# A change to a kernel

A Trainium2 kernel in raw Bass for eight cores. Each change is traced through the code before it is run; then its result is given, and at the end why.

## The inputs

From the reference program:

~~~python
D_MODEL = 2048
BATCH = 8
SEQ = 2048
DEPTH = 1
HEAD_DIM = 64
BLOCK = 128
SWA_WINDOW = 128
SWA_Q_HEADS = (D_MODEL // 2) // HEAD_DIM
SWA_KV_HEADS = max(1, SWA_Q_HEADS // 8)
SWA_GROUP = SWA_Q_HEADS // SWA_KV_HEADS
DIFF_V_DIM = 2 * HEAD_DIM
DIFF_HEADS = (D_MODEL // 2) // DIFF_V_DIM
D_FF = -(-(8 * D_MODEL) // (3 * 256)) * 256
PLE_DIM = 256
EPS = 1e-6
W_SWA_Q = SWA_Q_HEADS * HEAD_DIM
W_SWA_KV = SWA_KV_HEADS * HEAD_DIM
W_DIFF_QK = DIFF_HEADS * 2 * HEAD_DIM
W_DIFF_V = DIFF_HEADS * DIFF_V_DIM
IN_WIDTH = W_SWA_Q + 2 * W_SWA_KV + 2 * W_DIFF_QK + W_DIFF_V
SPLITS = tuple(int(c) for c in np.cumsum([W_SWA_Q, W_SWA_KV, W_SWA_KV, W_DIFF_QK, W_DIFF_QK]))
MIX_WIDTH = W_SWA_Q + W_DIFF_V
kernel_name = "hybrid_swa_sink_diff_attn_block"
def setup_inputs(seed: int = 0) -> dict:
    key = jax.random.key(seed)
    ks = jax.random.split(key, 24)
    f32 = jnp.float32
    def w(k, shape, fan_in):
        return jax.random.normal(k, shape, f32) * (fan_in ** -0.5)
    def gain(k, shape):
        return 1.0 + 0.01 * jax.random.normal(k, shape, f32)
    return {
        "x": jax.random.normal(ks[0], (BATCH, SEQ, D_MODEL), f32),
        "p": jax.random.normal(ks[1], (DEPTH, BATCH, SEQ, PLE_DIM), f32),
        "g_attn": gain(ks[2], (DEPTH, D_MODEL)),
        "w_in": w(ks[3], (DEPTH, D_MODEL, IN_WIDTH), D_MODEL),
        "qn_swa": gain(ks[4], (DEPTH, HEAD_DIM)),
        "kn_swa": gain(ks[5], (DEPTH, HEAD_DIM)),
        "sinks": jax.random.normal(ks[6], (DEPTH, SWA_Q_HEADS), f32),
        "qn_diff": gain(ks[7], (DEPTH, HEAD_DIM)),
        "kn_diff": gain(ks[8], (DEPTH, HEAD_DIM)),
        "lambda_q1": 0.1 * jax.random.normal(ks[9], (DEPTH, HEAD_DIM), f32),
        "lambda_k1": 0.1 * jax.random.normal(ks[10], (DEPTH, HEAD_DIM), f32),
        "lambda_q2": 0.1 * jax.random.normal(ks[11], (DEPTH, HEAD_DIM), f32),
        "lambda_k2": 0.1 * jax.random.normal(ks[12], (DEPTH, HEAD_DIM), f32),
        "g_sub": gain(ks[13], (DEPTH, DIFF_V_DIM)),
        "w_out": w(ks[14], (DEPTH, MIX_WIDTH, D_MODEL), MIX_WIDTH),
        "g_ffn": gain(ks[15], (DEPTH, D_MODEL)),
        "w_gate": w(ks[16], (DEPTH, D_MODEL, D_FF), D_MODEL),
        "w_up": w(ks[17], (DEPTH, D_MODEL, D_FF), D_MODEL),
        "w_down": w(ks[18], (DEPTH, D_FF, D_MODEL), D_FF),
        "g_ple": gain(ks[19], (DEPTH, D_MODEL)),
        "w_ple_gate": w(ks[20], (DEPTH, D_MODEL, D_MODEL), D_MODEL),
        "w_ple_proj": w(ks[21], (DEPTH, PLE_DIM, D_MODEL), PLE_DIM),
        "g_ple_out": gain(ks[22], (DEPTH, D_MODEL)),
    }
~~~

## The kernel

This version passes the check below. Parts that the changes do not touch are left out, as marked.

~~~python
import numpy as np
from contextlib import ExitStack
import concourse.bass as bass
import concourse.mybir as mybir
from concourse.bass_utils import run_bass_kernel_spmd
F32 = mybir.dt.float32
BF16 = mybir.dt.bfloat16
ALU = mybir.AluOpType
AF = mybir.ActivationFunctionType
AX = mybir.AxisListType
S = 2048
D = 2048
HT = S // 2
DFF = 5632
NF = DFF // 128
EPS = 1e-6
NEG = -30000.0
C_GATTN, C_GFFN, C_GPLE, C_GPO = 0, 16, 32, 48
C_QNS, C_KNS, C_QND, C_KND, C_GSUB = 64, 65, 66, 67, 68
C_SINK = 69
C_LQ1, C_LK1, C_LQ2, C_LK2 = 77, 141, 205, 269
C_SROW = 333
C_GSROW = 349
NCST = 480
class Once:
    def __init__(self, eng):
        self.eng = eng
        self.seen = {}
    def wait_ge(self, sem, v):
        if v > self.seen.get(sem.name, 0):
            self.eng.wait_ge(sem, v)
            self.seen[sem.name] = v
# ... lines 33 to 50 left out
    def step(self, *s):
        self.steps.append(s)
    def spend(self, ns):
        self.clk += ns
        self.settle()
    def settle(self, force=False):
        if self.busy:
            return
        self.busy = True
        while self.soon:
            i = min(range(len(self.soon)), key=lambda a: self.soon[a][0])
            if self.soon[i][0] > self.clk and not force:
                break
            self.soon.pop(i)[1]()
        self.busy = False
    def later(self, ns, fn):
        self.soon.append((self.clk + ns, fn))
    def rbank(self):
        b = self.ring % 3
        self.ring += 1
        return b
    def pbank(self):
        b = self.banks[self.nbank % len(self.banks)]
        self.nbank += 1
        return b
    def fill(self, ns):
        self.credit += ns
        while self.fil and self.credit > 0:
            t0 = self.clk
            c, fn = self.fil.pop(0)
            fn()
            self.spend(c)
            self.credit -= self.clk - t0
    def fill_all(self):
        self.credit = 0.0
        while self.fil:
            c, fn = self.fil.pop(0)
            fn()
            self.spend(c)
    def fill_cost(self):
        return sum(c for c, _ in self.fil) * 1.1
# ... lines 92 to 94 left out
        def mm(k):
            if k == 0:
                me['ch'] = len(self.qk)
                self.qk.append((wi, c0, tc, self.pbank(), dst))
            self.step('mm', me['ch'], k)
            if k == 15:
                self.step('square', me['ch'])
                self.later(800, split)
        def split():
            self.step('split', me['ch'])
            self.later(wait_ss, ss)
        def ss():
            self.step('ss', me['ch'], self.rbank())
            self.clk += 432
            self.later(900, lambda: self.step('fin', me['ch']))
        return [(216, lambda k=k: mm(k)) for k in range(16)]
    def v_chunk(self, wi, c0, ncol, tb0, dst):
        me = {}
        nt = 512 // ncol
        def mm(i, k):
            if i == 0 and k == 0:
                me['vc'] = len(self.vc)
                self.vc.append((wi, c0, ncol, tb0, self.pbank(), dst))
            self.step('vm', me['vc'], i, k)
            if i == nt - 1 and k == 15:
                self.step('vout', me['vc'])
        return [(ncol * 0.43, lambda i=i, k=k: mm(i, k)) for i in range(nt) for k in range(16)]
    def wload(self, wi):
        return [(0, lambda: self.step('wload', wi))] if wi < 17 else []
    def head_qk(self, h, wi):
        out = []
        for tc in range(4):
            out += self.qk_chunk(wi, 0, tc, ('dq', h))
            out += self.qk_chunk(wi, 128, tc, ('dk', h))
        return out + self.wload(wi + 3)
    def pair_v(self, pr, wi, half):
        out = []
        for j in range(half * 4, half * 4 + 4):
            out += self.v_chunk(wi, 0, 256, j * 2, ('dv', pr, j))
        return out + (self.wload(wi + 3) if half == 1 else [])
    def head_zero(self, s, then):
        for i in range(4):
            self.later(300 + 4500 * i, lambda i=i: self.step('zero', s, i))
        self.later(300 + 4500 * 4, then)
# ... lines 139 to 203 left out
        def front(n, par, kb):
            i = self.nsc
            self.nsc += 1
            self.step('lscore', i, g, n, par, kb, self.rbank())
            self.spend(216)
            self.fill(ratio * 216)
            return i
        def back(n, par, kb, i):
            self.step('lval', i, g, n, par, kb)
            self.spend(112)
            self.fill(ratio * 112)
            if kb == n:
                self.step('lout', i, g, n, par)
                if par == 1:
                    self.later(1100, lambda: tpose(n))
        def tpose(n):
            self.step('ltp', g, n, self.rbank())
            self.clk += 240
# ... lines 222 to 235 left out
        def front(c, m, j):
            n = 512 - max(0, j - 4 * c) * 128
            i = self.nsc
            self.nsc += 1
            self.step('score', i, h, c, m, j, self.rbank())
            self.spend(n * 0.42)
            self.fill(ratio * n * 0.42)
            return i
        def back(c, m, j, i):
            if j == 0:
                self.fill(bnd)
            self.step('val', i, h, c, m, j)
            n = 512 - max(0, j - 4 * c) * 128
            self.spend(n * 0.42)
            self.fill(ratio * n * 0.42)
            if j == 4 * c + 3:
                self.step('out', i, h, c, m)
                if m == 1:
                    self.later(4000, lambda: fin1(c))
        def fin1(c):
            self.step('orstd', h, c)
            self.later(1200, lambda: fin2(c))
        def fin2(c):
            self.step('onorm', h, c)
            self.later(3500, lambda: fin3(c))
        def fin3(c):
            self.step('tp', h, c, self.rbank())
            self.clk += 240
# ... lines 264 to 286 left out
def build_nc():
    nc = bass.Bass("TRN2", target_bir_lowering=False)
    dt_in = lambda n, s, d=F32: nc.dram_tensor(n, s, d, kind="ExternalInput").ap()
# ... lines 290 to 302 left out
    tb_c = dt_in("tb_c", [128, 256])
    outT = nc.dram_tensor("outT", [D, S], F32, kind="ExternalOutput").ap()
    hbuf = nc.dram_tensor("hbuf", [D, S], F32, kind="Internal").ap()
    ybuf = nc.dram_tensor("ybuf", [D, S], BF16, kind="Internal").ap()
    r3buf = nc.dram_tensor("r3buf", [128, S], F32, kind="Internal").ap()
    r1buf = nc.dram_tensor("r1buf", [128, HT], F32, kind="Internal").ap()
    accbuf = nc.dram_tensor("accbuf", [128, HT], F32, kind="Internal").ap()
    vbuf = nc.dram_tensor("vbuf", [D, HT], BF16, kind="Internal").ap()
    xv = xT.rearrange("(kc p) s -> p kc s", p=128)
    yv = ybuf.rearrange("(kc p) s -> p kc s", p=128)
    vbv = vbuf.rearrange("(kc p) s -> p kc s", p=128)
# ... lines 314 to 319 left out
    QK, VC = plan.qk, plan.vc
# ... lines 321 to 333 left out
    DVE_CASTS = min(i for i, c in enumerate(QK) if c[0] >= 8)
    ARENA_B = 204 * 1024
    with ExitStack() as st:
        T = lambda name, shape, dt: st.enter_context(nc.sbuf_tensor(name, shape, dt))
        sem = lambda name: st.enter_context(nc.semaphore(name))
# ... lines 339 to 342 left out
        ones_f = T("ones_f", [128, 128], F32)
# ... lines 344 to 347 left out
        psall = st.enter_context(nc.psum_tensor("psall", [128, 4096], F32))
        ps = [psall[:, i * 512:(i + 1) * 512] for i in range(8)]
        psb = [a.bitcast(BF16) for a in ps]
        def at(kb, shape, dt):
            esz = 2 if dt == BF16 else 4
            n = int(np.prod(shape[1:]))
            off = int(kb * 1024)
            assert off + n * esz <= ARENA_B
            v = arena[:, off // 2:(off + n * esz) // 2]
            if dt != BF16:
                v = v.bitcast(dt)
            if len(shape) == 3:
                v = v.rearrange("p (a b) -> p a b", a=shape[1], b=shape[2])
            return v
# ... lines 362 to 369 left out
        ebuf = [at(176 + i, [128, 512], BF16) for i in range(6)]
# ... lines 371 to 376 left out
        dq = [[at(88 + 16 * s_ + 4 * m, [128, S], BF16) for m in range(2)] for s_ in range(2)]
        dk = [[at(96 + 16 * s_ + 4 * m, [128, S], BF16) for m in range(2)] for s_ in range(2)]
# ... lines 379 to 418 left out
        h1 = [at(180 + 4 * i, [128, HT], F32) for i in range(3)]
        us = [at(192 + 2 * i, [128, HT], BF16) for i in range(2)]
        sqE = at(196, [128, HT], F32)
        acc2 = at(200, [128, HT], F32)
        uG = at(0, [128, 16, HT], BF16)
        u0p = at(100, [128, 16, HT], BF16)
        wpp = at(40, [128, 2, D], BF16)
        pTb = at(48, [128, 2, S], BF16)
        wp = [at(o, [128, 16, 256], BF16) for o in (32, 56, 64, 72)]
        r3 = at(156, [128, S], F32)
        r2 = [at(164, [128, HT], F32), acc2]
# ... lines 430 to 433 left out
        maskb = cb[:, 0:128]
        ident = cb[:, 128:256]
# ... lines 436 to 438 left out
        smc = lambda i: sm[:, i * 4:i * 4 + 4]
        def wide(ap, n):
            return bass.AP(ap.tensor, ap.offset, [list(ap.ap[0]), [1, 4], [0, n]])
        def O_of(h, m):
            b0 = (6, 4)[m] if h == 7 else 6
            return psall[:, b0 * 512:(b0 + 2) * 512].rearrange("p (a b) -> p a b", a=4, b=256), b0
        order = [(nb * 4 + n2, hf) for nb in range(4) for hf in (1, 0) for n2 in range(4)]
        H1C = [6, 5, 5]
        HTC = [11, 11, 10]
        NSTD = 3
        NBLK = NF
        RC = [15, 15, 14]
        WC = [11, 11, 10]
# ... lines 452 to 457 left out
        d_cst, d_cb, d_tbl, d_gram = sem("d_cst"), sem("d_cb"), sem("d_tbl"), sem("d_gram")
# ... lines 459 to 462 left out
        d_r3, d_r1, d_acc, d_v = sem("d_r3"), sem("d_r1"), sem("d_acc"), sem("d_v")
        d_h1, d_h1s, d_us = sems("d_h1_", 3), sems("d_h1s", 3), sems("d_us", 2)
        d_wp, d_pp = sems("d_wp", 4), sem("d_pp")
# ... lines 466 to 469 left out
        s_mm, s_sq, s_hia, s_hiv, s_lo = sem("s_mm"), sem("s_sq"), sem("s_hia"), sem("s_hiv"), sem("s_lo")
        s_ss, s_ln, s_rt, s_fin = sem("s_ss"), sem("s_ln"), sem("s_rt"), sem("s_fin")
        s_vm, s_vout = sem("s_vm"), sem("s_vout")
        s_sc, s_add, s_exp, s_mask, s_val = sem("s_sc"), sem("s_add"), sem("s_exp"), sem("s_mask"), sem("s_val")
        s_den, s_rec, s_oev = sem("s_den"), sem("s_rec"), sem("s_oev")
        s_ltp, s_yst = sem("s_ltp"), sem("s_yst")
        s_od, s_odq, s_osum, s_oln, s_ors = sem("s_od"), sem("s_odq"), sem("s_osum"), sem("s_oln"), sem("s_ors")
        s_odn, s_ytk, s_tp, s_ys = sem("s_odn"), sem("s_ytk"), sem("s_tp"), sem("s_ys")
        s_gm, s_ghi, s_glo, s_pm, s_pd, s_pss = sem("s_gm"), sem("s_ghi"), sem("s_glo"), sem("s_pm"), sem("s_pd"), sem("s_pss")
        s_rm, s_rl, s_rs = sem("s_rm"), sem("s_rl"), sem("s_rs")
# ... lines 480 to 483 left out
        s_wdh, s_dn, s_h1, s_v, s_esq, s_eacc, s_eaccv = (sem("s_wdh"), sem("s_dn"), sem("s_h1"), sem("s_v"), sem("s_esq"),
                                                          sem("s_eacc"), sem("s_eaccv"))
        s_pg, s_pp, s_sgs, s_sig, s_tt, s_tm, s_out = (sem("s_pg"), sem("s_pp"), sem("s_sgs"), sem("s_sig"), sem("s_tt"),
                                                       sem("s_tm"), sem("s_out"))
        def tensor(pe):
# ... lines 489 to 492 left out
            def steps(todo):
                nonlocal nst, nev
                for p in todo:
# ... lines 496 to 546 left out
                    elif kind == 'lval':
# ... lines 548 to 554 left out
                        for q in range(4):
                            mm = pe.matmul(ps[ob][:, q * 128:q * 128 + 65], lhsT=ebuf[i % 6][:, q * 128:q * 128 + 128],
                                           rhs=vag[g][:, kb, 0:65], start=q == 0 and kb == max(n - 1, 0), stop=kb == n,
                                           skip_group_check=True)
                        mm.then_inc(s_val, 1)
                        if kb == n:
                            nev += 1
                            free[ob] = (s_oev, nev)
                    elif kind == 'ltp':
                        g, n, b = p[1:]
                        w.wait_ge(*free[b])
                        w.wait_ge(d_cb, 16)
                        w.wait_ge(s_oev, g * 32 + n * 2 + 2)
                        for q in range(4):
# ... lines 569 to 571 left out
                    elif kind == 'score':
                        i, h, c, m, j, b = p[1:]
                        N = 512 - max(0, j - 4 * c) * 128
                        q0 = c * 512 + 512 - N
                        w.wait_ge(*free[b])
                        w.wait_ge(s_fin, ch_of[('dk', h), c] + 1)
                        w.wait_ge(d_aug[h % 2], 64 * (h // 2 + 1))
                        pe.matmul(ps[b][:, 0:N], lhsT=dk[h % 2][m][:, j * 128:j * 128 + 128], rhs=dq[h % 2][m][:, q0:q0 + N],
                                  start=True, stop=True).then_inc(s_sc, 1)
                        free[b] = (s_exp, i + 1)
                    elif kind == 'val':
                        i, h, c, m, j = p[1:]
                        jk = max(0, j - 4 * c)
                        O, ob = O_of(h, m)
                        V = vd[((h // 2) % 2) * 2 + h % 2]
                        if j == 0:
                            w.wait_ge(*free[ob])
                            w.wait_ge(*free[ob + 1])
                            w.wait_ge(s_vout, vc_of['dv', h // 2, 7] + 1)
                            w.wait_ge(s_vones, 2 + 2 * (h // 2 + 1))
                        if j >= 4 * c:
                            w.wait_ge(s_mask, (h * 4 + c) * 8 + m * 4 + j - 4 * c + 1)
                        else:
                            w.wait_ge(s_exp, i + 1)
                        for q in range(jk, 4):
                            mm = pe.matmul(O[:, q, 0:129], lhsT=ebuf[i % 6][:, (q - jk) * 128:(q - jk) * 128 + 128],
                                           rhs=V[:, j, 0:129], start=j == 0 and q % 2 == 0, stop=j == 4 * c + q,
                                           skip_group_check=True)
                        mm.then_inc(s_val, 1)
                        if j == 4 * c + 3:
                            nev += 1
# ... lines 603 to 664 left out
            def settle(b):
                w.wait_ge(*free[b])
# ... lines 667 to 687 left out
            def seven_block(hf, blk):
                sb, gi = sb_of(hf, blk), hf * 22 + blk // 2
                W, E = raw[blk % 3], ext[blk % 2]
                P, Q, X, Y = [4 * (blk % 2) + i for i in range(4)]
                def product(bank, weights, c0, k0, u, first, done):
                    for k in range(8):
                        mm = pe.matmul(ps[bank], lhsT=weights[:, k0 + k, c0:c0 + 128], rhs=u[:, k, :], start=first and k == 0,
                                       stop=done and k == 7, skip_group_check=True)
                    mm.then_inc(s_prod, 1)
# ... lines 697 to 713 left out
                free[Q] = (s_w, 2 * sb + 2)
                free[Y] = (s_c, 2 * sb + 1)
                free[X] = (s_c, 2 * sb + 2)
            for hf in range(2):
                for blk in range(NBLK):
                    if std(hf, blk):
                        plain_block(blk)
                    else:
                        seven_block(hf, blk)
                for n in range(16):
                    di = hf * 16 + n
                    bb = ((0, 1), (2, 3), (4, 5), (6, 7))[n % 4]
                    settle(bb[0])
                    settle(bb[1])
                    for f in range(NF):
                        q = 2 * n + f // 22
# ... lines 730 to 738 left out
                        if f == 21:
                            mm.then_inc(s_wdh, 1)
            for i, (n, hf) in enumerate(order):
                u = uG if hf == 1 else u0p
                gb, eb = ((0, 1), (2, 3)) if i % 2 == 0 else ((4, 5), (6, 7))
                wi = n // 2
                w.wait_ge(d_wp[wi % 4], 16 * (wi // 4 + 1))
                settle(gb[0])
                settle(gb[1])
                for k in range(16):
                    if hf == 1:
                        w.wait_ge(s_v, 16 + k + 1)
                    else:
                        w.wait_ge(d_v, 64)
                    for t in range(2):
                        mm = pe.matmul(ps[gb[t]], lhsT=wp[wi % 4][:, k, (n % 2) * 128:(n % 2) * 128 + 128],
                                       rhs=u[:, k, t * 512:t * 512 + 512], start=k == 0, stop=k == 15)
                        if k == 15:
                            mm.then_inc(s_pg, 1)
                            free[gb[t]] = (s_sgs, 2 * i + t + 1)
                if i == 0:
                    w.wait_ge(s_eaccv, 2)
                    w.wait_ge(d_acc, 32)
                    for j in range(4):
                        settle(4 + j)
                        pe.matmul(ps[4 + j], lhsT=ones_f[:], rhs=r2[j // 2][:, j % 2 * 512:j % 2 * 512 + 512], start=True,
                                  stop=True).then_inc(s_rm, 1)
                        free[4 + j] = (s_rl, j + 9)
                    w.wait_ge(d_pp, 32)
                settle(eb[0])
                settle(eb[1])
                for t in range(2):
                    for kc in range(2):
                        mm = pe.matmul(ps[eb[t]], lhsT=wpp[:, kc, n * 128:n * 128 + 128],
                                       rhs=pTb[:, kc, hf * HT + t * 512:hf * HT + t * 512 + 512], start=kc == 0, stop=kc == 1)
                    mm.then_inc(s_pp, 1)
                    free[eb[t]] = (s_tt, 2 * i + t + 1)
        def scalar(act):
            w = Once(act)
            w.wait_ge(s_lam, 2)
            act.activation(out=drv[:, 14:16], in_=drv[:, 12:14], func=AF.Exp).then_inc(s_lexp, 1)
            act.activation(out=est[:], in_=cst[:, C_SROW:C_SROW + 16], func=AF.Exp).then_inc(s_lexp, 1)
            def steps(todo):
                for p in todo:
# ... lines 783 to 835 left out
                    elif kind == 'score':
                        i, h, c, m, j, b = p[1:]
                        N = 512 - max(0, j - 4 * c) * 128
# ... lines 839 to 851 left out
            for n in range(16):
                for pr in range(2):
                    oi = 2 * n + pr
                    if oi == 1:
                        for i in range(4):
# ... lines 857 to 861 left out
                            w.wait_ge(s_rl, i + 1)
                            act.activation(out=r, in_=r, func=AF.Exp, scale=-0.5).then_inc(s_rs, 1)
                    gc = cst[:, C_GFFN + n:C_GFFN + n + 1]
                    w.wait_ge(s_h, 2 * oi + 2)
                    if pr == 0:
                        act.activation(out=uF[:, n, :], in_=ht[oi % 3], func=AF.Copy, scale=gc).then_inc(s_u, 1)
                    if n == 0:
                        act.activation(out=rall[:, pr * HT:(pr + 1) * HT], in_=ht[oi % 3], func=AF.Square).then_inc(s_hsq, 1)
# ... lines 870 to 875 left out
            for i in range(4):
                r = rall[:, i * 512:i * 512 + 512]
                w.wait_ge(s_rm, i + 5)
                act.activation(out=r, in_=ps[4 + i], func=AF.Ln, scale=1.0 / D, bias=EPS).then_inc(s_rl, 1)
                w.wait_ge(s_rl, i + 5)
                act.activation(out=r, in_=r, func=AF.Exp, scale=-0.5).then_inc(s_rs, 1)
            def copy_of(hf, blk, i, idx):
                sb = sb_of(hf, blk)
                w.wait_ge(s_prod, 7 * sb + idx)
                act.activation(out=set_of(hf, blk)[2][sb % 2][i], in_=ps[4 * (blk % 2) + i], func=AF.Copy).then_inc(s_snap, 1)
            for hf in range(2):
                for blk in range(NBLK):
                    gi, sb = hf * 22 + blk // 2, sb_of(hf, blk)
                    sl, up, sn = set_of(hf, blk)
# ... lines 890 to 898 left out
                    if hf == 1 and blk == 4:
                        for q in range(3):
                            w.wait_ge(d_h1s[q], 16 * H1C[q])
                        w.wait_ge(d_us[0], 128)
                        w.wait_ge(d_us[1], 128)
                        w.wait_ge(d_acc, 16)
                    w.wait_ge(s_w, 2 * sb - 2)
                    copy_of(hf, blk, 0, 1)
# ... lines 907 to 917 left out
                for n in range(16):
                    di = hf * 16 + n
                    gc = cst[:, C_GPLE + n:C_GPLE + n + 1]
                    w.wait_ge(s_h1, 2 * di + 2)
                    if hf == 0:
                        w.wait_ge(d_us[n % 2], 16 * (n // 2))
                        act.activation(out=us[n % 2], in_=h1[n % 3], func=AF.Copy, scale=gc).then_inc(s_v, 1)
                    else:
                        act.activation(out=uG[:, n, :], in_=h1[n % 3], func=AF.Copy, scale=gc).then_inc(s_v, 1)
                    if n == 0:
                        act.activation(out=acc2, in_=h1[0], func=AF.Square).then_inc(s_esq, 1)
                    else:
                        if n == 1:
                            w.wait_ge(s_eaccv, hf)
                        else:
                            w.wait_ge(s_eacc, hf * 14 + n - 1)
                        act.activation(out=sqE, in_=h1[n % 3], func=AF.Square).then_inc(s_esq, 1)
            for j in range(4):
                r = r2[j // 2][:, j % 2 * 512:j % 2 * 512 + 512]
                w.wait_ge(s_rm, j + 9)
                act.activation(out=r, in_=ps[4 + j], func=AF.Ln, scale=1.0 / D, bias=EPS).then_inc(s_rl, 1)
                w.wait_ge(s_rl, j + 9)
                act.activation(out=r, in_=r, func=AF.Exp, scale=-0.5).then_inc(s_rs, 1)
            for v in range(64):
                w.wait_ge(s_sgs, v + 1)
                act.activation(out=sg[v % 4], in_=sg[v % 4], func=AF.Sigmoid).then_inc(s_sig, 1)
        def vector(dve):
            w = Once(dve)
# ... lines 946 to 954 left out
            dve.tensor_tensor(out=lam_t[:, 64:128], in0=cst[:, C_LQ2:C_LQ2 + 64], in1=cst[:, C_LK2:C_LK2 + 64],
                              op=ALU.mult).then_inc(s_setup, 1)
            w.wait_ge(s_setup, 2)
            dve.reduce_sum(out=drv[:, 12:13], in_=lam_t[:, 0:64], axis=AX.X).then_inc(s_lam, 1)
            dve.reduce_sum(out=drv[:, 13:14], in_=lam_t[:, 64:128], axis=AX.X).then_inc(s_lam, 1)
            w.wait_ge(s_lexp, 1)
            dve.tensor_tensor(out=drv[:, 3:4], in0=drv[:, 15:16], in1=drv[:, 14:15], op=ALU.subtract).then_inc(s_setup, 1)
            w.wait_ge(s_setup, 3)
            dve.tensor_scalar(out=drv[:, 3:4], in0=drv[:, 3:4], scalar1=-0.2, scalar2=None, op0=ALU.add, op1=ALU.bypass)
            dve.tensor_scalar(out=gsr, in0=gsr, scalar1=0.8, scalar2=None, op0=ALU.mult, op1=ALU.bypass).then_inc(s_setup, 1)
            w.wait_ge(s_setup, 4)
            for g in range(2):
# ... lines 967 to 972 left out
            def steps(todo):
                nonlocal nev, nrec, nsd
                for p in todo:
# ... lines 976 to 1028 left out
                    elif kind == 'lscore':
                        i, g, n, par, kb, b = p[1:]
                        w.wait_ge(d_tbl, 16)
                        w.wait_ge(s_sc, i + 1)
                        w.wait_ge(s_exp, i - 2)
                        dve.tensor_tensor(out=ta[i % 3], in0=ps[b], in1=tbl[:, (0 if kb == n else 1) * 4 + g * 2 + par, :],
                                          op=ALU.add).then_inc(s_add, 1)
                    elif kind == 'lout':
                        i, g, n, par = p[1:]
                        O = ps[6 + par].rearrange("p (a b) -> p a b", a=4, b=128)
                        e0 = (g * 2 + par) * 4
                        d4, r4 = smc(nev % 4 * 2), smc(nev % 4 * 2 + 1)
                        w.wait_ge(s_val, i + 1)
                        dve.tensor_tensor(out=d4, in0=O[:, :, 64], in1=est[:, e0:e0 + 4], op=ALU.add).then_inc(s_den, 1)
                        w.wait_ge(s_den, nev + 1)
# ... lines 1044 to 1046 left out
                        dve.tensor_tensor(out=yk[n % 2].rearrange("p (a b c) -> p a b c", a=4, b=2, c=64)[:, :, par, :],
                                          in0=O[:, :, 0:64], in1=wide(r4, 64), op=ALU.mult).then_inc(s_oev, 1)
                        nev += 1
                    elif kind == 'score':
                        i, h, c, m, j, b = p[1:]
                        if j >= 4 * c:
                            e = ebuf[i % 6][:, 0:128]
                            w.wait_ge(d_cb, 16)
                            w.wait_ge(s_exp, i + 1)
                            dve.tensor_tensor(out=e, in0=e, in1=maskb, op=ALU.mult).then_inc(s_mask, 1)
                    elif kind == 'out':
                        i, h, c, m = p[1:]
                        o = h * 4 + c
                        O = O_of(h, m)[0]
                        r4 = smc(nev % 4 * 2)
                        w.wait_ge(s_val, i + 1)
                        dve.reciprocal(out=r4, in_=O[:, :, 128]).then_inc(s_rec, 1)
                        w.wait_ge(s_rec, nev + 1)
                        dst = atb[o % 2] if m == 0 else od[o % 2]
                        dve.tensor_tensor(out=dst, in0=O[:, :, 0:128], in1=wide(r4, 128), op=ALU.mult).then_inc(s_oev, 1)
                        nev += 1
                        if m == 1:
# ... lines 1069 to 1072 left out
                            w.wait_ge(d_yst[0], 64)
                            dve.tensor_tensor(out=sqd, in0=dst, in1=dst, op=ALU.mult).then_inc(s_odq, 1)
                            w.wait_ge(s_odq, o + 1)
                            dve.reduce_sum(out=smc(8 + o % 8), in_=sqd, axis=AX.X).then_inc(s_osum, 1)
                    elif kind == 'onorm':
                        o = p[1] * 4 + p[2]
# ... lines 1079 to 1125 left out
            def weight_sums(hf, blk):
                sb = sb_of(hf, blk)
                W, E = raw[blk % 3], ext[blk % 2]
# ... lines 1129 to 1163 left out
            def product(blk, gi, c, x, sil_no):
                f, t = 2 * (blk // 2) + c // 2, c % 2
                w.wait_ge(s_sil, 4 * gi + sil_no)
                dve.tensor_tensor(out=aT[:, f, t * 512:t * 512 + 512], in0=x, in1=set_of(gi // 22, blk)[0][c], op=ALU.mult).then_inc(s_a, 1)
            KN = {1: 0, 2: 1, 4: 2, 6: 3, 7: 4, 9: 5, 11: 6, 12: 7}
            KK = {0: (0, 1), 1: (2,), 2: (3, 4), 3: (5,), 4: (6, 7), 5: ()}
            for hf in range(2):
                for blk in range(NBLK):
                    gi, sb, up = hf * 22 + blk // 2, sb_of(hf, blk), blk % 2
                    sl, ut, sn = set_of(hf, blk)
                    B = [ps[4 * up + i] for i in range(4)]
# ... lines 1175 to 1259 left out
            def free_w(wi):
                kind, c = last_of_w[wi]
                w.wait_ge(s_mm if kind == 'qk' else s_vm, c + 1)
# ... lines 1263 to 1340 left out
            def load_raw(hf, blk):
                pool.dma_start(out=raw[blk % 3], in_=(w_gate, w_up)[blk % 2][blk // 2]).then_inc(d_raw[blk % 3], 16)
            def load_wd(q):
                pool.dma_start(out=wd[q % 3], in_=w_down[q // 2][:, q % 2 * 22:q % 2 * 22 + 22, :]).then_inc(d_wd[q % 3], 16)
            def block_done(hf, blk):
                if std(hf, blk):
                    w.wait_ge(s_std, 4 * blk + 4)
                else:
                    w.wait_ge(s_prod, 7 * sb_of(hf, blk) + 7)
# ... lines 1350 to 1414 left out
        def sync(sp):
            w = Once(sp)
            def load_x(i):
                tc, pc = i // 4, i % 4
                sp.dma_start(out=xpc[i % 6], in_=xv[:, pc * 4:(pc + 1) * 4, tc * 512:(tc + 1) * 512]).then_inc(d_x[i % 6], 16)
            def load_xc(oi):
                n, pr = oi // 2, oi % 2
                sp.dma_start(out=xc[oi % 4], in_=xT[n * 128:(n + 1) * 128, pr * HT:(pr + 1) * HT]).then_inc(d_xc[oi % 4], 16)
            def load_y(k0, k1):
                sp.dma_start(out=yT[:, k0:k1, :], in_=yv[:, k0:k1, :]).then_inc(d_yT[k0 // 14], 16)
# ... lines 1425 to 1477 left out
            for n in range(16):
                for pr in range(2):
# ... lines 1480 to 1486 left out
                    if oi == 3:
                        w.wait_ge(s_rs, 4)
                        sp.dma_start(out=r3buf, in_=rstd3).then_inc(d_r3, 16)
            def load_hr(hf, kk):
                for i in range(2):
                    k = kk + 8 * i
                    if hf == 0:
                        w.wait_ge(d_ht[2 * k % 3], 16 * (2 * k // 3 + 1))
                    sp.dma_start(out=hr[hf][kk % 2][i], in_=hbuf[k * 128:(k + 1) * 128, hf * HT:(hf + 1) * HT]).then_inc(d_hr[kk % 2], 16)
            for kk in range(8):
                if kk >= 2:
                    w.wait_ge(s_un, 4 * kk - 4)
                load_hr(0, kk)
                if kk == 1:
                    w.wait_ge(s_rs, 8)
                    sp.dma_start(out=r1buf, in_=rall[:, HT:S]).then_inc(d_r1, 16)
            def load_h3(i):
                n, hf = order[i]
                w.wait_ge(d_h1s[n % 3], 16 * (hf * H1C[n % 3] + n // 3 + 1))
                if hf == 0:
                    w.wait_ge(d_h1s[n % 3], 16 * H1C[n % 3])
                sp.dma_start(out=h3[i % 5], in_=hbuf[n * 128:(n + 1) * 128, hf * HT:(hf + 1) * HT]).then_inc(d_h3[i % 5], 16)
            for hf in range(2):
                def load_h1(n):
                    sp.dma_start(out=h1[n % 3], in_=hbuf[n * 128:(n + 1) * 128, hf * HT:(hf + 1) * HT]).then_inc(d_h1[n % 3], 16)
                for q in range(3):
                    w.wait_ge(d_ht[q], 16 * HTC[q])
# ... lines 1514 to 1518 left out
                if hf == 0:
                    w.wait_ge(d_r1, 16)
                    sp.dma_start(out=rs1, in_=r1buf).then_inc(d_r1, 16)
                else:
                    w.wait_ge(s_prod, 7 * sb_of(1, NBLK))
                    sp.dma_start(out=r3, in_=r3buf).then_inc(d_r3, 16)
                    sp.dma_start(out=r2[0], in_=accbuf).then_inc(d_acc, 16)
                for n in range(16):
                    di = hf * 16 + n
                    if n + 1 < 16:
                        if n >= 2:
                            w.wait_ge(d_h1s[(n + 1) % 3], 16 * (hf * H1C[(n + 1) % 3] + (n + 1) // 3))
                            w.wait_ge(s_esq, di - 1)
                        load_h1(n + 1)
                    if hf == 0 and n == 0:
                        load_hr(1, 0)
                    if hf == 0:
                        w.wait_ge(s_v, n + 1)
                        sp.dma_start(out=vbuf[n * 128:(n + 1) * 128, :], in_=us[n % 2]).then_inc(d_us[n % 2], 16)
                    w.wait_ge(s_h1, 2 * di + 2)
                    sp.dma_start(out=hbuf[n * 128:(n + 1) * 128, hf * HT:(hf + 1) * HT], in_=h1[n % 3]).then_inc(d_h1s[n % 3], 16)
                    if hf == 0 and n in (1, 2, 4, 6, 7, 9, 11):
                        kk = (1, 2, 4, 6, 7, 9, 11).index(n) + 1
# ... lines 1542 to 1547 left out
                if hf == 0:
                    w.wait_ge(s_eaccv, 1)
                    sp.dma_start(out=accbuf, in_=acc2).then_inc(d_acc, 16)
            w.wait_ge(s_dn, 64)
            for q in range(2):
                w.wait_ge(d_us[q], 128)
            for gk in range(4):
                sp.dma_start(out=u0p[:, gk * 4:(gk + 1) * 4, :], in_=vbv[:, gk * 4:(gk + 1) * 4, :]).then_inc(d_v, 16)
            for i, (n, hf) in enumerate(order):
                if i + 4 < 32:
                    w.wait_ge(s_out, 2 * i)
                    load_h3(i + 4)
                if i < 31:
                    w.wait_ge(s_out, 2 * i + 2)
                    sp.dma_start(out=outT[n * 128:(n + 1) * 128, hf * HT:(hf + 1) * HT], in_=o3[i % 4]).then_inc(d_o3[i % 4], 16)
                else:
                    for t in range(2):
# ... lines 1565 to 1576 left out
def _tables():
# ... lines 1578 to 1582 left out
    for kind in range(2):
        dist = (q - k) if kind == 0 else (q - k + 128.0)
        valid = (dist >= 0) & (dist < 128)
        for g in range(2):
            for par in range(2):
                for i in range(4):
                    H = 8 * g + 2 * i + par
# ... lines 1590 to 1596 left out
        aug[h, 1, 0] = 1.0
        aug[h, 1, 1] = -sl_d[h] * (t % 128)
        aug[h, 1, 2] = -sl_d[h] * 128.0 * ((t // 128) % 4)
    tb_c = np.concatenate([np.where(q - k >= 0, 1.0, 0.0), np.eye(128)], axis=1).astype(np.float32)
    return (tb_swa.reshape(128, 4096), aug.reshape(48, S), tb_c)
def _pack_consts(g_attn, g_ffn, g_ple, g_ple_out, qn_swa, kn_swa, qn_diff, kn_diff, g_sub, sinks, lq1, lk1, lq2, lk2):
    c = np.zeros((128, NCST), np.float32)
    c[:, C_GATTN:C_GATTN + 16] = g_attn.reshape(16, 128).T
    c[:, C_GFFN:C_GFFN + 16] = g_ffn.reshape(16, 128).T
    c[:, C_GPLE:C_GPLE + 16] = g_ple.reshape(16, 128).T
    c[:, C_GPO:C_GPO + 16] = g_ple_out.reshape(16, 128).T
    c[:, C_QNS] = np.tile(qn_swa, 2)
    c[:, C_KNS] = np.tile(kn_swa, 2)
    c[:, C_QND] = np.tile(qn_diff, 2)
    c[:, C_KND] = np.tile(kn_diff, 2)
    c[:, C_GSUB] = g_sub
    for g in range(2):
        for i in range(4):
            c[0:64, C_SINK + g * 4 + i] = sinks[8 * g + 2 * i]
            c[64:128, C_SINK + g * 4 + i] = sinks[8 * g + 2 * i + 1]
    for g in range(2):
        for par in range(2):
            for i in range(4):
                c[:, C_SROW + (g * 2 + par) * 4 + i] = sinks[8 * g + 2 * i + par]
    c[:, C_GSROW:C_GSROW + 128] = g_sub[None, :]
    c[:, C_LQ1:C_LQ1 + 64] = lq1[None, :]
    c[:, C_LK1:C_LK1 + 64] = lk1[None, :]
    c[:, C_LQ2:C_LQ2 + 64] = lq2[None, :]
    c[:, C_LK2:C_LK2 + 64] = lk2[None, :]
    return c
def _blocks(w, nc):
    k, n = w.shape
    return np.ascontiguousarray(w.reshape(k // 128, 128, n // nc, nc).transpose(2, 1, 0, 3))
def _w_in_cols():
    r = lambda a, n: list(range(a, a + n))
    cols = r(1024, 256) + r(0, 1024)
    qk = lambda h: r(1280 + h * 128, 128) + r(2304 + h * 128, 128)
    vv = lambda pr: r(3328 + pr * 256, 256)
    cols += vv(0) + qk(0) + vv(1) + qk(1) + qk(2) + vv(2) + qk(3) + qk(4) + vv(3) + qk(5) + qk(6) + qk(7)
    return np.asarray(cols)
# ... lines 1637 to 1645 left out
    tb_swa, aug, tb_c = _tables()
# ... lines 1647 to 1664 left out
~~~

## The check

Each version is built for the chip and then run in the instruction-level simulator with its race detector on. The run must end, and the outputs must be finite and agree with the reference within bounds. A version can fail by a data race, a semaphore race, a deadlock, NaN or inf, wrong values, a read of memory that it has not written, or a refusal by the build. The simulator fills memory that was never written with NaN and refuses most reads of bytes that still belong to an earlier tile.

## Change 1, to the kernel above

~~~diff
--- before.py
+++ after.py
@@ -307,7 +307,7 @@
     r3buf = nc.dram_tensor("r3buf", [128, S], F32, kind="Internal").ap()
     r1buf = nc.dram_tensor("r1buf", [128, HT], F32, kind="Internal").ap()
     accbuf = nc.dram_tensor("accbuf", [128, HT], F32, kind="Internal").ap()
-    vbuf = nc.dram_tensor("vbuf", [D, HT], BF16, kind="Internal").ap()
+    vbuf = nc.dram_tensor("vbuf", [D, S], BF16, kind="Internal").ap()
     xv = xT.rearrange("(kc p) s -> p kc s", p=128)
     yv = ybuf.rearrange("(kc p) s -> p kc s", p=128)
     vbv = vbuf.rearrange("(kc p) s -> p kc s", p=128)
@@ -420,8 +420,7 @@
         us = [at(192 + 2 * i, [128, HT], BF16) for i in range(2)]
         sqE = at(196, [128, HT], F32)
         acc2 = at(200, [128, HT], F32)
-        uG = at(0, [128, 16, HT], BF16)
-        u0p = at(100, [128, 16, HT], BF16)
+        uP = [at(o, [128, 16, HT], BF16) for o in (0, 100)]
         wpp = at(40, [128, 2, D], BF16)
         pTb = at(48, [128, 2, S], BF16)
         wp = [at(o, [128, 16, 256], BF16) for o in (32, 56, 64, 72)]
@@ -442,7 +441,7 @@
         def O_of(h, m):
             b0 = (6, 4)[m] if h == 7 else 6
             return psall[:, b0 * 512:(b0 + 2) * 512].rearrange("p (a b) -> p a b", a=4, b=256), b0
-        order = [(nb * 4 + n2, hf) for nb in range(4) for hf in (1, 0) for n2 in range(4)]
+        order = [(nb * 4 + n2, hf) for nb in range(4) for hf in (0, 1) for n2 in range(4)]
         H1C = [6, 5, 5]
         HTC = [11, 11, 10]
         NSTD = 3
@@ -470,7 +469,7 @@
         s_mm, s_sq, s_hia, s_hiv, s_lo = sem("s_mm"), sem("s_sq"), sem("s_hia"), sem("s_hiv"), sem("s_lo")
         s_ss, s_ln, s_rt, s_fin = sem("s_ss"), sem("s_ln"), sem("s_rt"), sem("s_fin")
         s_vm, s_vout = sem("s_vm"), sem("s_vout")
-        s_sc, s_add, s_exp, s_mask, s_val = sem("s_sc"), sem("s_add"), sem("s_exp"), sem("s_mask"), sem("s_val")
+        s_sc, s_add, s_exp, s_val = sem("s_sc"), sem("s_add"), sem("s_exp"), sem("s_val")
         s_den, s_rec, s_oev = sem("s_den"), sem("s_rec"), sem("s_oev")
         s_ltp, s_yst = sem("s_ltp"), sem("s_yst")
         s_od, s_odq, s_osum, s_oln, s_ors = sem("s_od"), sem("s_odq"), sem("s_osum"), sem("s_oln"), sem("s_ors")
@@ -576,8 +575,12 @@
                         w.wait_ge(*free[b])
                         w.wait_ge(s_fin, ch_of[('dk', h), c] + 1)
                         w.wait_ge(d_aug[h % 2], 64 * (h // 2 + 1))
-                        pe.matmul(ps[b][:, 0:N], lhsT=dk[h % 2][m][:, j * 128:j * 128 + 128], rhs=dq[h % 2][m][:, q0:q0 + N],
-                                  start=True, stop=True).then_inc(s_sc, 1)
+                        mm = pe.matmul(ps[b][:, 0:N], lhsT=dk[h % 2][m][:, j * 128:j * 128 + 128], rhs=dq[h % 2][m][:, q0:q0 + N],
+                                       start=True, stop=j < 4 * c, skip_group_check=True)
+                        if j >= 4 * c:
+                            w.wait_ge(d_cb, 16)
+                            mm = pe.matmul(ps[b][:, 0:128], lhsT=ident, rhs=maskb, start=False, stop=True, skip_group_check=True)
+                        mm.then_inc(s_sc, 1)
                         free[b] = (s_exp, i + 1)
                     elif kind == 'val':
                         i, h, c, m, j = p[1:]
@@ -589,10 +592,7 @@
                             w.wait_ge(*free[ob + 1])
                             w.wait_ge(s_vout, vc_of['dv', h // 2, 7] + 1)
                             w.wait_ge(s_vones, 2 + 2 * (h // 2 + 1))
-                        if j >= 4 * c:
-                            w.wait_ge(s_mask, (h * 4 + c) * 8 + m * 4 + j - 4 * c + 1)
-                        else:
-                            w.wait_ge(s_exp, i + 1)
+                        w.wait_ge(s_exp, i + 1)
                         for q in range(jk, 4):
                             mm = pe.matmul(O[:, q, 0:129], lhsT=ebuf[i % 6][:, (q - jk) * 128:(q - jk) * 128 + 128],
                                            rhs=V[:, j, 0:129], start=j == 0 and q % 2 == 0, stop=j == 4 * c + q,
@@ -714,6 +714,12 @@
                 free[Q] = (s_w, 2 * sb + 2)
                 free[Y] = (s_c, 2 * sb + 1)
                 free[X] = (s_c, 2 * sb + 2)
+            def v_sums(hf, b0):
+                for t in range(2):
+                    settle(b0 + t)
+                    pe.matmul(ps[b0 + t], lhsT=ones_f[:], rhs=r2[hf][:, t * 512:t * 512 + 512], start=True,
+                              stop=True).then_inc(s_rm, 1)
+                    free[b0 + t] = (s_rl, 2 * hf + t + 9)
             for hf in range(2):
                 for blk in range(NBLK):
                     if std(hf, blk):
@@ -723,6 +729,9 @@
                 for n in range(16):
                     di = hf * 16 + n
                     bb = ((0, 1), (2, 3), (4, 5), (6, 7))[n % 4]
+                    if hf == 1 and n == 8:
+                        w.wait_ge(d_acc, 32)
+                        v_sums(0, 4)
                     settle(bb[0])
                     settle(bb[1])
                     for f in range(NF):
@@ -739,32 +748,21 @@
                         if f == 21:
                             mm.then_inc(s_wdh, 1)
             for i, (n, hf) in enumerate(order):
-                u = uG if hf == 1 else u0p
+                u = uP[hf]
                 gb, eb = ((0, 1), (2, 3)) if i % 2 == 0 else ((4, 5), (6, 7))
                 wi = n // 2
                 w.wait_ge(d_wp[wi % 4], 16 * (wi // 4 + 1))
                 settle(gb[0])
                 settle(gb[1])
                 for k in range(16):
-                    if hf == 1:
-                        w.wait_ge(s_v, 16 + k + 1)
-                    else:
-                        w.wait_ge(d_v, 64)
+                    w.wait_ge(d_v, 64 * hf + 16 * (k // 4 + 1))
                     for t in range(2):
                         mm = pe.matmul(ps[gb[t]], lhsT=wp[wi % 4][:, k, (n % 2) * 128:(n % 2) * 128 + 128],
                                        rhs=u[:, k, t * 512:t * 512 + 512], start=k == 0, stop=k == 15)
                         if k == 15:
                             mm.then_inc(s_pg, 1)
                             free[gb[t]] = (s_sgs, 2 * i + t + 1)
-                if i == 0:
-                    w.wait_ge(s_eaccv, 2)
-                    w.wait_ge(d_acc, 32)
-                    for j in range(4):
-                        settle(4 + j)
-                        pe.matmul(ps[4 + j], lhsT=ones_f[:], rhs=r2[j // 2][:, j % 2 * 512:j % 2 * 512 + 512], start=True,
-                                  stop=True).then_inc(s_rm, 1)
-                        free[4 + j] = (s_rl, j + 9)
-                    w.wait_ge(d_pp, 32)
+                w.wait_ge(d_pp, 32)
                 settle(eb[0])
                 settle(eb[1])
                 for t in range(2):
@@ -773,6 +771,9 @@
                                        rhs=pTb[:, kc, hf * HT + t * 512:hf * HT + t * 512 + 512], start=kc == 0, stop=kc == 1)
                     mm.then_inc(s_pp, 1)
                     free[eb[t]] = (s_tt, 2 * i + t + 1)
+                if i == 0:
+                    w.wait_ge(s_eaccv, 2)
+                    v_sums(1, 6)
         def scalar(act):
             w = Once(act)
             w.wait_ge(s_lam, 2)
@@ -883,6 +884,13 @@
                 sb = sb_of(hf, blk)
                 w.wait_ge(s_prod, 7 * sb + idx)
                 act.activation(out=set_of(hf, blk)[2][sb % 2][i], in_=ps[4 * (blk % 2) + i], func=AF.Copy).then_inc(s_snap, 1)
+            def v_rstd(hf, b0):
+                for t in range(2):
+                    r = r2[hf][:, t * 512:t * 512 + 512]
+                    w.wait_ge(s_rm, 2 * hf + t + 9)
+                    act.activation(out=r, in_=ps[b0 + t], func=AF.Ln, scale=1.0 / D, bias=EPS).then_inc(s_rl, 1)
+                    w.wait_ge(s_rl, 2 * hf + t + 9)
+                    act.activation(out=r, in_=r, func=AF.Exp, scale=-0.5).then_inc(s_rs, 1)
             for hf in range(2):
                 for blk in range(NBLK):
                     gi, sb = hf * 22 + blk // 2, sb_of(hf, blk)
@@ -918,12 +926,11 @@
                 for n in range(16):
                     di = hf * 16 + n
                     gc = cst[:, C_GPLE + n:C_GPLE + n + 1]
+                    if hf == 1 and n == 8:
+                        v_rstd(0, 4)
                     w.wait_ge(s_h1, 2 * di + 2)
-                    if hf == 0:
-                        w.wait_ge(d_us[n % 2], 16 * (n // 2))
-                        act.activation(out=us[n % 2], in_=h1[n % 3], func=AF.Copy, scale=gc).then_inc(s_v, 1)
-                    else:
-                        act.activation(out=uG[:, n, :], in_=h1[n % 3], func=AF.Copy, scale=gc).then_inc(s_v, 1)
+                    w.wait_ge(d_us[n % 2], 16 * (hf * 8 + n // 2))
+                    act.activation(out=us[n % 2], in_=h1[n % 3], func=AF.Copy, scale=gc).then_inc(s_v, 1)
                     if n == 0:
                         act.activation(out=acc2, in_=h1[0], func=AF.Square).then_inc(s_esq, 1)
                     else:
@@ -932,13 +939,9 @@
                         else:
                             w.wait_ge(s_eacc, hf * 14 + n - 1)
                         act.activation(out=sqE, in_=h1[n % 3], func=AF.Square).then_inc(s_esq, 1)
-            for j in range(4):
-                r = r2[j // 2][:, j % 2 * 512:j % 2 * 512 + 512]
-                w.wait_ge(s_rm, j + 9)
-                act.activation(out=r, in_=ps[4 + j], func=AF.Ln, scale=1.0 / D, bias=EPS).then_inc(s_rl, 1)
-                w.wait_ge(s_rl, j + 9)
-                act.activation(out=r, in_=r, func=AF.Exp, scale=-0.5).then_inc(s_rs, 1)
             for v in range(64):
+                if v == 2:
+                    v_rstd(1, 6)
                 w.wait_ge(s_sgs, v + 1)
                 act.activation(out=sg[v % 4], in_=sg[v % 4], func=AF.Sigmoid).then_inc(s_sig, 1)
         def vector(dve):
@@ -1047,13 +1050,6 @@
                         dve.tensor_tensor(out=yk[n % 2].rearrange("p (a b c) -> p a b c", a=4, b=2, c=64)[:, :, par, :],
                                           in0=O[:, :, 0:64], in1=wide(r4, 64), op=ALU.mult).then_inc(s_oev, 1)
                         nev += 1
-                    elif kind == 'score':
-                        i, h, c, m, j, b = p[1:]
-                        if j >= 4 * c:
-                            e = ebuf[i % 6][:, 0:128]
-                            w.wait_ge(d_cb, 16)
-                            w.wait_ge(s_exp, i + 1)
-                            dve.tensor_tensor(out=e, in0=e, in1=maskb, op=ALU.mult).then_inc(s_mask, 1)
                     elif kind == 'out':
                         i, h, c, m = p[1:]
                         o = h * 4 + c
@@ -1506,6 +1502,11 @@
                 if hf == 0:
                     w.wait_ge(d_h1s[n % 3], 16 * H1C[n % 3])
                 sp.dma_start(out=h3[i % 5], in_=hbuf[n * 128:(n + 1) * 128, hf * HT:(hf + 1) * HT]).then_inc(d_h3[i % 5], 16)
+            def load_v(hf, gk):
+                for q in range(2):
+                    w.wait_ge(d_us[q], 128 * (hf + 1))
+                sp.dma_start(out=uP[hf][:, gk * 4:(gk + 1) * 4, :],
+                             in_=vbv[:, gk * 4:(gk + 1) * 4, hf * HT:(hf + 1) * HT]).then_inc(d_v, 16)
             for hf in range(2):
                 def load_h1(n):
                     sp.dma_start(out=h1[n % 3], in_=hbuf[n * 128:(n + 1) * 128, hf * HT:(hf + 1) * HT]).then_inc(d_h1[n % 3], 16)
@@ -1532,9 +1533,10 @@
                         load_h1(n + 1)
                     if hf == 0 and n == 0:
                         load_hr(1, 0)
-                    if hf == 0:
-                        w.wait_ge(s_v, n + 1)
-                        sp.dma_start(out=vbuf[n * 128:(n + 1) * 128, :], in_=us[n % 2]).then_inc(d_us[n % 2], 16)
+                    if hf == 1 and n in (2, 5, 8, 11):
+                        load_v(0, n // 3)
+                    w.wait_ge(s_v, di + 1)
+                    sp.dma_start(out=vbuf[n * 128:(n + 1) * 128, hf * HT:(hf + 1) * HT], in_=us[n % 2]).then_inc(d_us[n % 2], 16)
                     w.wait_ge(s_h1, 2 * di + 2)
                     sp.dma_start(out=hbuf[n * 128:(n + 1) * 128, hf * HT:(hf + 1) * HT], in_=h1[n % 3]).then_inc(d_h1s[n % 3], 16)
                     if hf == 0 and n in (1, 2, 4, 6, 7, 9, 11):
@@ -1549,10 +1551,8 @@
                     w.wait_ge(s_eaccv, 1)
                     sp.dma_start(out=accbuf, in_=acc2).then_inc(d_acc, 16)
             w.wait_ge(s_dn, 64)
-            for q in range(2):
-                w.wait_ge(d_us[q], 128)
             for gk in range(4):
-                sp.dma_start(out=u0p[:, gk * 4:(gk + 1) * 4, :], in_=vbv[:, gk * 4:(gk + 1) * 4, :]).then_inc(d_v, 16)
+                load_v(1, gk)
             for i, (n, hf) in enumerate(order):
                 if i + 4 < 32:
                     w.wait_ge(s_out, 2 * i)
@@ -1597,7 +1597,7 @@
         aug[h, 1, 0] = 1.0
         aug[h, 1, 1] = -sl_d[h] * (t % 128)
         aug[h, 1, 2] = -sl_d[h] * 128.0 * ((t // 128) % 4)
-    tb_c = np.concatenate([np.where(q - k >= 0, 1.0, 0.0), np.eye(128)], axis=1).astype(np.float32)
+    tb_c = np.concatenate([np.where(q - k >= 0, 0.0, NEG), np.eye(128)], axis=1).astype(np.float32)
     return (tb_swa.reshape(128, 4096), aug.reshape(48, S), tb_c)
 def _pack_consts(g_attn, g_ffn, g_ple, g_ple_out, qn_swa, kn_swa, qn_diff, kn_diff, g_sub, sinks, lq1, lk1, lq2, lk2):
     c = np.zeros((128, NCST), np.float32)
~~~

### Trace

1. The diff in order.
- `vbuf` grows from `[D, HT]` to `[D, S]`.
- `uG` (0 KB) and `u0p` (100 KB) become `uP[0]`, `uP[1]` at the same offsets.
- `order` takes hf 0 before hf 1.
- `s_mask` goes. PE adds an `ident`/`maskb` matmul into `ps[b][:, 0:128]` on diagonal blocks, `val` waits on `s_exp`, and the DVE multiply is removed. `tb_c` holds 0/NEG instead of 1/0.
- `v_sums`/`v_rstd` split the four last RMS sums: half 0 at hf 1, n 8 (banks 4, 5), half 1 after i 0 (banks 6, 7). They touch `s_rm`, `s_rl`, `s_rs`, `d_acc`.
- The PE wait before `uP` reads becomes `d_v >= 64 * hf + 16 * (k // 4 + 1)`. The `d_pp` wait now stands in every trip.
- ACT writes `us` in both halves. SP stores both halves to `vbuf` (`d_us`), and `load_v` reads them back (`d_v`), for half 0 at n = 2, 5, 8, 11 of hf 1.

2. Mask by matmul: does it add the right thing in the right columns? For c=1, j=5, N=384 and q0=640: columns 0:128 are queries 640..767 and the keys are 640..767, so this is the diagonal block. `lhsT=ident` gives ident.T @ maskb = maskb, with keys on partitions, the orientation in which the old multiply used it. The first matmul has start and covers 0:384; the second has no start, so it adds where the bits are set. The Trainium skill's PSUM page states that a matmul without `first_mm` adds where the bit is set, and the immediately preceding matmul set them. Both operands are the bf16 halves of `cb`. NEG is finite and its exponential underflows to 0.

3. Is `cb` there, and does each semaphore still add up? `w.wait_ge(d_cb, 16)` precedes the new matmul. Only `mm.then_inc(s_sc, 1)` on the last of the pair counts, so `s_sc` still rises by one per score. `val` waits `s_exp >= i + 1`, written by ACT from the summed bank. DVE no longer touches `ebuf`, so nothing else has to be awaited there. Any use of `s_mask` in omitted lines cannot be judged.

4. `v_sums(0, 4)` at hf 1, n 8: are banks 4 and 5 free, and are the counts right? n=6 used (4, 5); `settle` waits for its evacuation. Then `s_rm` goes 8 to 10 and `free[4] = (s_rl, 9)`, `free[5] = (s_rl, 10)`. ACT at n 8 waits `s_rm` 9, does Ln (`s_rl` 9), waits 9, Exp; then 10. PE's n=10 settles on `s_rl` 9 and 10. `d_acc >= 32` covers the accbuf store and the load into `r2[0]`, issued on SP before the n loop. ACT at n 8 needs only PE work that precedes n=8, and evacuating n=6 needs no ACT step beyond n 7. No cycle appears.

5. `v_sums(1, 6)`: it stands after the i=0 matmuls; `s_eaccv >= 2` guards `acc2`. `s_rm` reaches 12, and `free[6], free[7]` become `s_rl` 11 and 12. i=1 uses (4,5) and then (6,7), and settles on those. ACT does sigmoids v=0 and 1 first, needing `s_sgs` 2, whose DVE multiply should need only `r2[0]`. The DVE `s_rs` wait of that phase lies in omitted lines; were it 12 at i=0, ACT and DVE would lock. That cannot be decided from the printed lines.

6. `us` in half 1: is 192..196 KB free? ACT writes `us[0]` after `s_h1 >= 34`, which follows down-projection matmuls that read all of `aT`; whatever the product phase kept there was consumed to make `aT`. Reuse: n=2 waits `d_us[0] >= 16 * 9 = 144`, the half-1 n=0 store. n=15 waits 16*15=240 on `d_us[1]`. The last totals are 256 each, and `load_v(1, gk)` waits for 256.

7. `load_v(0, 0)` at n=2: can the wait `d_us >= 128` be met by half-1 stores instead of half-0 ones? The n=0 store of half 1 follows `s_v` 17, and ACT had itself waited for 128 before that. So 128 stood before any later increment could start, which closes the question. The destination 0..32 KB was read by PE products; SP waited `s_prod >= 7 * sb_of(1, NBLK)`. The gk indices 2//3, 5//3, 8//3, 11//3 are 0, 1, 2, 3.

8. `d_v`: which increments can meet each PE wait? All eight loads do `.then_inc(d_v, 16)` on one semaphore. SP issues loads 0..3 at n = 2, 5, 8, 11 and never waits on `d_v` between them; its other waits there (`s_h1`, `s_v`, `d_h1s`, `s_esq`) are on other semaphores. Loads 4..7 follow `s_dn >= 64`, again without a `d_v` wait. At i=0 PE waits 16 at k=0, 32 at k=4, 48 at k=8, 64 at k=12.

9. Does 16 imply that load 0 has landed? The Trainium skill's DMA page says that a DMA's increments come singly from up to 16 engines that finish independently, and that when two DMAs in flight share a semaphore a count can be filled by the later one's early completions. Completion is not FIFO for the issuing queue either. If both were in flight, eight increments from load 0 and eight from load 1 would satisfy 16, while part of rows 0..3 is still missing.

10. Could another event order load 0 before load 1 starts? PE, ACT and DVE wait on `d_v` nowhere in the hf 1 loop as printed, and `uP[0]` is first read at i=0. So no consumer's wait on `d_v` gates SP between loads. The long time between n=2 and n=5 would by itself be timing, not an order.

11. Does the old total of 64 still protect half 0 at k=12? Formerly the four loads were the only increments on `d_v`, so 64 meant all of them. Now `load_v(1, 0)` may be issued after `s_dn` 64 while PE is at i=0. If nothing required the first four to be complete, it can contribute to 64, and even that wait is ambiguous. For hf 1 (i=4), the waits 80, 96 and 112 are partial counts of loads 4..7, which SP issues back to back; only 128 is the total.

12. Rest: `load_h3` waits are correct per (n, hf) in either order; `d_pp` in each trip is elided after the first by `Once`; `vbuf` halves are disjoint columns, so half-1 stores do not touch what `load_v(0, ...)` reads.

13. Weighing. The masks, banks, `s_rl`/`s_rm` counts and `us` reuse hold. The certain fault on the printed lines is `d_v`: several DMAs, of which loads 4..7 are unordered, increment one semaphore while PE waits for intermediate values, first at i=0, k=0. It exists on every schedule as a missing order, whatever the simulated timing. An unordered read of `uP` is its consequence, and the unseen `s_rs` wait is only a possibility. The forecast is a semaphore race reported on `d_v`.

Verdict before the run: it fails with a semaphore race (chance of passing: 10 in 100).

### Result

The version failed with a semaphore race.

~~~text
SemaphoreRace: PE (I-18576) waits for semaphore $144 d_v >= 80, which can be met by SP (I-31932) (incremented it to 80) and also by SP (I-31935) (incremented it to 128): on hardware the wait may pass after either.
~~~

## Trying a fix

Step 11 found it. PE waits for `d_v >= 80`; the message names SP's increments to 80 and 128, two of the four `load_v(1, gk)` loads. A repair must make PE wait for full totals and keep half 1's increments behind half 0's 64.

~~~diff
--- before.py
+++ after.py
@@ -756,5 +756,5 @@
                 settle(gb[1])
                 for k in range(16):
-                    w.wait_ge(d_v, 64 * hf + 16 * (k // 4 + 1))
+                    w.wait_ge(d_v, 64 * (hf + 1))
                     for t in range(2):
                         mm = pe.matmul(ps[gb[t]], lhsT=wp[wi % 4][:, k, (n % 2) * 128:(n % 2) * 128 + 128],
@@ -1552,4 +1552,5 @@
                     sp.dma_start(out=accbuf, in_=acc2).then_inc(d_acc, 16)
             w.wait_ge(s_dn, 64)
+            w.wait_ge(d_v, 64)
             for gk in range(4):
                 load_v(1, gk)
~~~

A count of 64 now takes all four half-0 loads, and the half-1 loads start only after SP has seen it; 128 is the final total. No wait on an intermediate count remains. SP's new wait needs only loads issued earlier, so it closes no cycle, and no semaphore is added. The risk is a hidden fault, chiefly the unseen DVE wait on `s_rs`; the message's reach to the wait of i=4 makes a lock there less likely. Chance of passing: 82 in 100.

The patched version passed the check.

The pass confirms the patched waits; the patched version was not run on a chip. It cures the fault and gives up matmuls on early quarters while later ones load. SP's `w.wait_ge(d_v, 64)` answers step 11's doubt. The sentence before the patch, "A repair must make PE wait for full totals and keep half 1's increments behind half 0's 64", is too strong: a semaphore per load would keep the quarters and would need no order between the halves' increments. The forecast's remark on `s_rs` guessed at left-out lines.

## Why change 1 failed

The Trainium skill's DMA page supplies the rule: each transfer's increments come from engines that finish independently, so two transfers in flight can fill one count. A partial count of such transfers names no load, and a chip could multiply rows of `uP` that have not landed. The first kernel made only four loads on `d_v` and waited for all 64 before any read of `u0p`.

The trace in hindsight. The forecast was right. Steps 8, 9 and 11 decided it; step 11 lists the reported wait.

Step 13's "first at i=0, k=0" is true only of the first partial wait, the wait of 16; the message reports the one at i = 4, k = 0, on the back-to-back `load_v(1, gk)` loads.

Step 8's list "(`s_h1`, `s_v`, `d_h1s`, `s_esq`)" does not name `d_us`, on which `load_v(0, 0)` waits ahead of load 0; `Once` drops that wait in the three later half-0 loads, so the list stands.

Step 11's doubt about 64 is closed in the patched version: SP sees 64 before it issues `load_v(1, 0)`, so half 1's increments come after those that PE's wait counted. The pass also settles step 5's possible lock over `s_rs` and step 3's unseen uses of `s_mask`, both resting on left-out lines.

To carry over. When one wait for a group's total is split into waits for each transfer, check whether several DMAs in flight increment that same semaphore; if so, a partial count identifies no transfer, whatever the issue order on the queue. When a second group joins the semaphore and a wait counts only the first group's total, every DMA of the second group has to be ordered after that wait or after the first group's increments; a semaphore of its own avoids the question.
